# Input projection phase: separate semaphores for the epsilon constant and the gain load

A Trainium2 kernel in raw Bass, reviewed for correctness before it was run.

## The reference

~~~python
import jax, jax.numpy as jnp
from jax import lax
import numpy as np
D_MODEL = 1024
BATCH = 1
SEQ = 2048
DEPTH = 1
DEC_BATCH = 8
DEC_SEQ = 8
PAST_LEN = 8192
PAGE_SIZE = 128
A_HEADS = 8
A_HEAD_DIM = 64
D_A = A_HEADS * A_HEAD_DIM
Q_BLOCK = 128
FORGET_BIAS = 3.0
B_HEADS = 4
B_KEY_DIM = 64
B_VAL_DIM = 128
D_BK = B_HEADS * B_KEY_DIM
D_B = B_HEADS * B_VAL_DIM
GLA_LOW_RANK = 16
GLA_TAU = 16.0
GLA_CHUNK = 64
D_C = D_MODEL // 2
CONV_W = 3
N_BRANCH = 3
EPS = 1e-6
SPLIT_SIZES = (D_A, D_A, D_A, A_HEADS, D_A,
               D_BK, D_BK, D_B, GLA_LOW_RANK, D_B,
               D_C, D_C, D_C, D_C,
               N_BRANCH * D_MODEL)
N_IN = sum(SPLIT_SIZES)
kernel_name = 'hybrid_fox_gla_shortconv_decode_step'
def rms_norm(x, g):
    xf = x.astype(jnp.float32)
    y = xf * lax.rsqrt(jnp.mean(xf * xf, axis=-1, keepdims=True) + EPS) * g.astype(jnp.float32)
    return y.astype(x.dtype)
def split_columns(z):
    idx = [int(i) for i in np.cumsum(SPLIT_SIZES)[:-1]]
    return jnp.split(z, idx, axis=-1)
def fox_attention(q, k, v, fq, fk, q_pos, k_pos):
    bsz, tq, h, dh = q.shape
    blk = min(Q_BLOCK, tq)
    nb = -(-tq // blk)
    pad = nb * blk - tq
    qp = jnp.pad(q, ((0, 0), (0, pad), (0, 0), (0, 0)))
    fqp = jnp.pad(fq, ((0, 0), (0, pad), (0, 0)))
    posp = jnp.pad(q_pos, (0, pad), mode='edge')
    qb = qp.reshape(bsz, nb, blk, h, dh).transpose(1, 0, 2, 3, 4)
    fqb = fqp.reshape(bsz, nb, blk, h).transpose(1, 0, 2, 3)
    pb = posp.reshape(nb, blk)
    fk_t = fk.transpose(0, 2, 1)
    scale = dh ** -0.5
    def one_block(args):
        qi, fi, pi = args
        s = jnp.einsum('bqhd,bkhd->bhqk', qi, k, preferred_element_type=jnp.float32) * scale
        s = s + fi.transpose(0, 2, 1)[..., :, None] - fk_t[..., None, :]
        mask = k_pos[None, :] <= pi[:, None]
        s = jnp.where(mask, s, -jnp.inf)
        p = jax.nn.softmax(s, axis=-1)
        return jnp.einsum('bhqk,bkhd->bqhd', p.astype(v.dtype), v)
    out = lax.map(one_block, (qb, fqb, pb))
    return out.transpose(1, 0, 2, 3, 4).reshape(bsz, nb * blk, h, dh)[:, :tq]
def gla_chunked(q, k, v, log_a, s0):
    bsz, t, h, dk = q.shape
    dv = v.shape[-1]
    c = min(GLA_CHUNK, t)
    n = -(-t // c)
    pad = n * c - t
    def to_chunks(a):
        a = jnp.pad(a.astype(jnp.float32), ((0, 0), (0, pad), (0, 0), (0, 0)))
        return a.reshape(bsz, n, c, h, a.shape[-1]).transpose(1, 0, 3, 2, 4)
    qc = to_chunks(q * (dk ** -0.5))
    kc = to_chunks(k)
    vc = to_chunks(v)
    ac = to_chunks(log_a)
    causal = jnp.tril(jnp.ones((c, c), dtype=bool))
    def step(state, inp):
        qi, ki, vi, ai = inp
        b = jnp.cumsum(ai, axis=2)
        o_inter = jnp.einsum('bhtd,bhde->bhte', qi * jnp.exp(b), state)
        diff = b[:, :, :, None, :] - b[:, :, None, :, :]
        decay = jnp.exp(jnp.where(causal[:, :, None], diff, -jnp.inf))
        att = jnp.einsum('bhtd,bhsd,bhtsd->bhts', qi, ki, decay)
        o = o_inter + jnp.einsum('bhts,bhse->bhte', att, vi)
        b_last = b[:, :, -1:, :]
        new_state = (jnp.exp(b_last[:, :, 0, :])[..., None] * state
                     + jnp.einsum('bhsd,bhse->bhde', ki * jnp.exp(b_last - b), vi))
        return new_state, o
    s_final, oc = lax.scan(step, s0.astype(jnp.float32), (qc, kc, vc, ac))
    o = oc.transpose(1, 0, 3, 2, 4).reshape(bsz, n * c, h, dv)[:, :t]
    return o, s_final
def short_conv(u, buf, w):
    t = u.shape[1]
    ext = jnp.concatenate([buf.astype(u.dtype), u], axis=1)
    y = w[0] * ext[:, 0:t]
    for i in range(1, CONV_W):
        y = y + w[i] * ext[:, i:i + t]
    return y, ext[:, -(CONV_W - 1):]
def hybrid_layer(x, kv_past, gla_state, conv_state, g_norm, w_in, b_forget, w_gla_up, b_gla,
                 g_gla, conv_w, w_branch_a, w_branch_b, w_branch_c, w_out):
    bsz, t, _ = x.shape
    h = rms_norm(x, g_norm)
    z = jnp.einsum('btd,dn->btn', h, w_in)
    (qa, ka, va, fa, ga, qb, kb, vb, lrb, gb, xc, bc, cc, gc, mg) = split_columns(z)
    qa = qa.reshape(bsz, t, A_HEADS, A_HEAD_DIM)
    ka = ka.reshape(bsz, t, A_HEADS, A_HEAD_DIM)
    va = va.reshape(bsz, t, A_HEADS, A_HEAD_DIM)
    logf = jax.nn.log_sigmoid(fa.astype(jnp.float32) + b_forget.astype(jnp.float32))
    if kv_past is None:
        offset = 0
        k_all, v_all, logf_all = ka, va, logf
    else:
        k_past, v_past, logf_past = kv_past
        offset = k_past.shape[1]
        k_all = jnp.concatenate([k_past.astype(ka.dtype), ka], axis=1)
        v_all = jnp.concatenate([v_past.astype(va.dtype), va], axis=1)
        logf_all = jnp.concatenate([logf_past.astype(jnp.float32), logf], axis=1)
    cum_f = jnp.cumsum(logf_all, axis=1)
    q_pos = offset + jnp.arange(t)
    k_pos = jnp.arange(offset + t)
    ya = fox_attention(qa, k_all, v_all, cum_f[:, offset:], cum_f, q_pos, k_pos)
    ya = ya.reshape(bsz, t, D_A) * jax.nn.silu(ga)
    qb = qb.reshape(bsz, t, B_HEADS, B_KEY_DIM)
    kb = kb.reshape(bsz, t, B_HEADS, B_KEY_DIM)
    vb = vb.reshape(bsz, t, B_HEADS, B_VAL_DIM)
    a_logit = jnp.einsum('btr,rk->btk', lrb, w_gla_up) + b_gla
    log_a = (jax.nn.log_sigmoid(a_logit.astype(jnp.float32)) / GLA_TAU).reshape(bsz, t, B_HEADS, B_KEY_DIM)
    ob, gla_new = gla_chunked(qb, kb, vb, log_a, gla_state)
    ob = rms_norm(ob, g_gla.reshape(B_HEADS, B_VAL_DIM)).astype(x.dtype)
    yb = ob.reshape(bsz, t, D_B) * jax.nn.silu(gb)
    u = cc * xc
    yconv, conv_new = short_conv(u, conv_state, conv_w)
    yc = bc * yconv * jax.nn.silu(gc)
    gates = jax.nn.sigmoid(mg.astype(jnp.float32)).astype(x.dtype).reshape(bsz, t, N_BRANCH, D_MODEL)
    merged = (gates[:, :, 0] * jnp.einsum('bte,ed->btd', ya, w_branch_a)
              + gates[:, :, 1] * jnp.einsum('bte,ed->btd', yb, w_branch_b)
              + gates[:, :, 2] * jnp.einsum('bte,ed->btd', yc, w_branch_c))
    out = x + jnp.einsum('btd,de->bte', merged, w_out)
    return out, ka, va, logf, gla_new, conv_new
def setup_inputs(seed: int = 0) -> dict:
    key = jax.random.key(seed)
    ks = jax.random.split(key, 24)
    f32 = jnp.float32
    n_pages = PAST_LEN // PAGE_SIZE
    n_used = DEC_BATCH * n_pages
    n_pool = (n_used * 5) // 4
    def nrm(k, shape, s):
        return jax.random.normal(k, shape, f32) * s
    x_prompt = nrm(ks[0], (BATCH, SEQ, D_MODEL), 1.0)
    x_sample = nrm(ks[1], (DEC_BATCH, DEC_SEQ, D_MODEL), 1.0)
    cache_k = nrm(ks[2], (DEPTH, n_pool, PAGE_SIZE, A_HEADS, A_HEAD_DIM), 1.0)
    cache_v = nrm(ks[3], (DEPTH, n_pool, PAGE_SIZE, A_HEADS, A_HEAD_DIM), 1.0)
    cache_logf = jax.nn.log_sigmoid(FORGET_BIAS + nrm(ks[4], (DEPTH, n_pool, PAGE_SIZE, A_HEADS), 1.0))
    state_gla = nrm(ks[5], (DEPTH, DEC_BATCH, B_HEADS, B_KEY_DIM, B_VAL_DIM), 0.5)
    state_conv = nrm(ks[6], (DEPTH, DEC_BATCH, CONV_W - 1, D_C), 1.0)
    page_table = jax.random.permutation(ks[7], n_pool)[:n_used].reshape(DEC_BATCH, n_pages).astype(jnp.int32)
    g_norm = 1.0 + nrm(ks[8], (DEPTH, D_MODEL), 0.05)
    w_in = nrm(ks[9], (DEPTH, D_MODEL, N_IN), D_MODEL ** -0.5)
    b_forget = FORGET_BIAS + nrm(ks[10], (DEPTH, A_HEADS), 0.1)
    w_gla_up = nrm(ks[11], (DEPTH, GLA_LOW_RANK, D_BK), GLA_LOW_RANK ** -0.5)
    b_gla = nrm(ks[12], (DEPTH, D_BK), 0.01)
    g_gla = 1.0 + nrm(ks[13], (DEPTH, D_B), 0.05)
    conv_w = nrm(ks[14], (DEPTH, CONV_W, D_C), CONV_W ** -0.5)
    w_branch_a = nrm(ks[15], (DEPTH, D_A, D_MODEL), D_A ** -0.5)
    w_branch_b = nrm(ks[16], (DEPTH, D_B, D_MODEL), D_B ** -0.5)
    w_branch_c = nrm(ks[17], (DEPTH, D_C, D_MODEL), D_C ** -0.5)
    w_out = nrm(ks[18], (DEPTH, D_MODEL, D_MODEL), D_MODEL ** -0.5)
    g_final = 1.0 + nrm(ks[19], (D_MODEL,), 0.05)
    return {'x_prompt': x_prompt, 'x_sample': x_sample,
            'cache_k': cache_k, 'cache_v': cache_v, 'cache_logf': cache_logf,
            'state_gla': state_gla, 'state_conv': state_conv, 'page_table': page_table,
            'g_norm': g_norm, 'w_in': w_in, 'b_forget': b_forget, 'w_gla_up': w_gla_up,
            'b_gla': b_gla, 'g_gla': g_gla, 'conv_w': conv_w, 'w_branch_a': w_branch_a,
            'w_branch_b': w_branch_b, 'w_branch_c': w_branch_c, 'w_out': w_out, 'g_final': g_final}
def reference(x_prompt, x_sample, cache_k, cache_v, cache_logf, state_gla, state_conv, page_table,
              g_norm, w_in, b_forget, w_gla_up, b_gla, g_gla, conv_w, w_branch_a, w_branch_b,
              w_branch_c, w_out, g_final):
    n_pages = page_table.shape[1]
    past_len = n_pages * PAGE_SIZE
    bp = x_prompt.shape[0]
    bs = x_sample.shape[0]
    xp, xs = x_prompt, x_sample
    kp_l, vp_l, fp_l, ks_l, vs_l, fs_l = [], [], [], [], [], []
    gp_l, gs_l, cp_l, cs_l = [], [], [], []
    for l in range(DEPTH):
        lw = (g_norm[l], w_in[l], b_forget[l], w_gla_up[l], b_gla[l], g_gla[l], conv_w[l],
              w_branch_a[l], w_branch_b[l], w_branch_c[l], w_out[l])
        gla0 = jnp.zeros((bp, B_HEADS, B_KEY_DIM, B_VAL_DIM), jnp.float32)
        conv0 = jnp.zeros((bp, CONV_W - 1, D_C), xp.dtype)
        xp, kp, vp, fp, gp, cp = hybrid_layer(xp, None, gla0, conv0, *lw)
        k_past = cache_k[l][page_table].reshape(bs, past_len, A_HEADS, A_HEAD_DIM)
        v_past = cache_v[l][page_table].reshape(bs, past_len, A_HEADS, A_HEAD_DIM)
        f_past = cache_logf[l][page_table].reshape(bs, past_len, A_HEADS)
        xs, ksn, vsn, fsn, gsn, csn = hybrid_layer(xs, (k_past, v_past, f_past), state_gla[l], state_conv[l], *lw)
        kp_l.append(kp); vp_l.append(vp); fp_l.append(fp)
        ks_l.append(ksn); vs_l.append(vsn); fs_l.append(fsn)
        gp_l.append(gp); gs_l.append(gsn); cp_l.append(cp); cs_l.append(csn)
    y_prompt = rms_norm(xp, g_final)
    y_sample = rms_norm(xs, g_final)
    return (y_prompt, y_sample,
            jnp.stack(kp_l), jnp.stack(vp_l), jnp.stack(fp_l),
            jnp.stack(ks_l), jnp.stack(vs_l), jnp.stack(fs_l),
            jnp.stack(gp_l), jnp.stack(gs_l),
            jnp.stack(cp_l), jnp.stack(cs_l))
_drawn_inputs = setup_inputs
def setup_inputs(seed=0):
    import zlib
    import numpy as np
    out = dict(_drawn_inputs(seed))
    spreads = {}
    factors = {'cache_logf': 5.088, 'b_gla': 8.0, 'g_gla': 3.897}
    for name, (base, spread) in spreads.items():
        noise = np.random.default_rng([zlib.crc32(name.encode()), seed]).standard_normal(out[name].shape)
        drawn = base * np.exp(spread * noise) if base else spread * noise
        out[name] = __import__('jax').numpy.asarray(drawn.astype(out[name].dtype))
    for name, factor in factors.items():
        out[name] = (out[name] * factor).astype(out[name].dtype)
    return out
~~~

## The kernel before

This version failed with a semaphore race:

~~~text
SemaphoreRace: Activation (I-992) waits for semaphore $102 prj_const_ready >= 16, which can be met by Activation (I-990) (incremented it to 16) and also by Pool (I-57) (incremented it to 32): on hardware the wait may pass after either.
~~~

Parts that the change does not touch are left out, as marked.

~~~python
from contextlib import ExitStack
import concourse.bass as bass
from concourse import mybir
from concourse.alu_op_type import AluOpType as ALU
ACT = mybir.ActivationFunctionType
AX = mybir.AxisListType
F32 = mybir.dt.float32
F32R = mybir.dt.float32r
BF16 = mybir.dt.bfloat16
I32 = mybir.dt.int32
P = 128
D_MODEL = 1024
KC = D_MODEL // P
SEQ, DEC_BATCH, DEC_SEQ = 2048, 8, 8
PAST_LEN, PAGE = 8192, 128
N_PAGES = PAST_LEN // PAGE
CHUNK_PAGES = 4
CHUNKS = N_PAGES // CHUNK_PAGES
HEADS, HEAD_DIM = 8, 64
D_A = HEADS * HEAD_DIM
B_HEADS, B_KEY, B_VAL = 4, 64, 128
D_BK, D_B = B_HEADS * B_KEY, B_HEADS * B_VAL
LOW_RANK, GLA_TAU = 16, 16.0
D_C = D_MODEL // 2
CONV_W = 3
EPS = 1e-6
SAMPLE = DEC_BATCH * DEC_SEQ
PROMPT_TILES = SEQ // P
TILES = PROMPT_TILES + 1
ROWS = TILES * P
BLK = 512
Z_QA, Z_KA, Z_VA, Z_GA, Z_QKB, Z_VB, Z_GB, Z_XC, Z_BC, Z_CC, Z_GC, Z_MG = range(12)
N_BLOCKS = Z_MG + 3 * D_MODEL // BLK
TABLES = "natural_log_exp_and_others"
TAIL = HEADS + LOW_RANK
class Pool:
    def __init__(self, nc, stack, phase):
        self.nc, self.stack, self.phase = nc, stack, phase
        self.used = []
        stack.callback(self.clear)
    def clear(self):
        self.nc.clear_and_free_semaphores(self.used)
        self.nc.all_engine_barrier()
    def sb(self, name, shape, dt=F32):
        return self.stack.enter_context(self.nc.sbuf_tensor(f"{self.phase}_{name}", shape, dt))
    def ps(self, name, shape, dt=F32):
        return self.stack.enter_context(self.nc.psum_tensor(f"{self.phase}_{name}", shape, dt))
    def sem(self, name):
        self.used.append(self.nc.alloc_semaphore(f"{self.phase}_{name}"))
        return self.used[-1]
    def sems(self, name, n):
        return [self.sem(f"{name}{i}") for i in range(n)]
def make_identity(pool, ident, zeroed, ready):
    pool.memset(ident[:], 0.0).then_inc(zeroed, 1)
    pool.wait_ge(zeroed, 1)
    pool.affine_select(out=ident[:], in_=ident[:], compare_op=ALU.not_equal, fill=1.0, base=0,
                       pattern=[[-1, P]], channel_multiplier=1).then_inc(ready, 1)
def project(nc, x_all, g_norm, w_main, w_tail, z, tail_t, kv_out):
    W_RING, RAW, Z_RING, PS_RING = 9, 4, 3, 4
    LAST = TILES - 1
    w_view = w_main.rearrange("(k p) (b n) -> b k p n", p=P, n=BLK)
    TAIL_TILES = [range(0, 4), range(4, 8), range(8, 11), range(11, 14), range(14, 17)]
    SLICES = [(0, k) for k in range(KC)] + [("tail", 0)] + [(b, k) for b in range(1, N_BLOCKS) for k in range(KC)]
    SLICE_OF = {x: s for s, x in enumerate(SLICES)}
    UNITS = [(0, t) for t in range(TILES)] + [("tail", m) for m in range(len(TAIL_TILES))] + \
            [(b, t) for b in range(1, N_BLOCKS) for t in range(TILES)]
    UNIT_OF = {x: u for u, x in enumerate(UNITS)}
    def stores(x):
        return 2 if x[0] in (Z_KA, Z_VA) else 1
    STORED = [16 * sum(stores(x) for x in UNITS[u % Z_RING:u + 1:Z_RING]) for u in range(len(UNITS))]
    with ExitStack() as stack:
        m = Pool(nc, stack, "prj")
        ident = m.sb("ident", [P, P])
        gain = m.sb("gain", [P, D_MODEL])
        x_in = m.sb("x_in", [P, 2, D_MODEL])
        junk = m.sb("junk", [P, D_MODEL])
        sumsq = m.sb("sumsq", [P, TILES])
        log_ms = m.sb("log_ms", [P, TILES])
        rstd = m.sb("rstd", [P, TILES])
        eps = m.sb("eps", [P, 1])
        h_hi = m.sb("h_hi", [P, TILES, KC, P], F32R)
        h_lo = m.sb("h_lo", [P, TILES, KC, P], F32R)
        w_raw = m.sb("w_raw", [P, RAW, BLK])
        w_hi = m.sb("w_hi", [P, W_RING, BLK], F32R)
        w_lo = m.sb("w_lo", [P, W_RING, BLK], F32R)
        z_sb = m.sb("z_sb", [P, Z_RING, BLK])
        z_ps = m.ps("z_ps", [P, PS_RING, BLK])
        t_ps = m.ps("t_ps", [P, 2, 2, BLK])
        zeroed, ident_ready, const_ready = m.sem("zeroed"), m.sem("ident_ready"), m.sem("const_ready")
        x_loaded = m.sems("x_loaded", 2)
        squared, logged, rstd_ready = m.sem("squared"), m.sem("logged"), m.sem("rstd_ready")
        x_ready, turned = m.sem("x_ready"), m.sem("turned")
        hi_ready, lo_ready = m.sem("hi_ready"), m.sem("lo_ready")
        w_loaded = m.sems("w_loaded", RAW)
        whi_ready, wlo_ready, w_free = m.sem("whi_ready"), m.sem("wlo_ready"), m.sem("w_free")
        z_done, z_ready = m.sem("z_done"), m.sem("z_ready")
        z_stored = m.sems("z_stored", Z_RING)
        block = stack.enter_context(nc.Block())
        def columns(s):
            return KC * TAIL if SLICES[s][0] == "tail" else BLK
        def shape(x):
            b, t = x
            return (TAIL, len(TAIL_TILES[t]) * P) if b == "tail" else (P, BLK)
        def wait_slice_free(eng, b, k):
            if b == "tail":
                eng.wait_ge(z_done, UNIT_OF["tail", len(TAIL_TILES) - 1] + 1)
            elif k == KC - 1:
                eng.wait_ge(z_done, UNIT_OF[b, LAST] + 1)
            else:
                eng.wait_ge(w_free, b * (KC - 1) + k + 1)
        @block.gpsimd
        def _(pool):
            make_identity(pool, ident, zeroed, ident_ready)
            pool.memset(eps[:], EPS).then_inc(const_ready, 16)
        @block.sync
        def _(sp):
            def load_x(t):
                if t >= 2:
                    sp.wait_ge(turned, t - 1)
                sp.dma_start(x_in[:, t % 2], x_all[t * P:(t + 1) * P, :]).then_inc(x_loaded[t % 2], 16)
            def load_w(s):
                if s >= len(SLICES):
                    return
                if s >= RAW:
                    sp.wait_ge(wlo_ready, s - RAW + 1)
                if SLICES[s][0] == "tail":
                    dst = w_raw[:, s % RAW, 0:KC * TAIL].rearrange("p (k n) -> p k n", n=TAIL)
                    sp.dma_start(dst, w_tail.rearrange("(k p) n -> p k n", p=P)).then_inc(w_loaded[s % RAW], 16)
                else:
                    b, k = SLICES[s]
                    sp.dma_start(w_raw[:, s % RAW], w_view[b, k]).then_inc(w_loaded[s % RAW], 16)
            def store(b, t):
                u = UNIT_OF[b, t]
                slot = u % Z_RING
                sp.wait_ge(z_ready, u + 1)
                if b == "tail":
                    tiles = TAIL_TILES[t]
                    rows, cols = shape((b, t))
                    dst = tail_t[:, tiles[0] * P:(tiles[-1] + 1) * P]
                    sp.dma_start(dst, z_sb[0:rows, slot, 0:cols]).then_inc(z_stored[slot], 16)
                    return
                sp.dma_start(z[b, t * P:(t + 1) * P, :], z_sb[:, slot]).then_inc(z_stored[slot], 16)
                if b in (Z_KA, Z_VA):
                    prompt, sample = kv_out[b]
                    if t < LAST:
                        dst = prompt.rearrange("l n t h d -> (l n t) (h d)")[t * P:(t + 1) * P, :]
                        sp.dma_start(dst, z_sb[:, slot]).then_inc(z_stored[slot], 16)
                    else:
                        dst = sample.rearrange("l n t h d -> (l n t) (h d)")
                        sp.dma_start(dst, z_sb[0:SAMPLE, slot]).then_inc(z_stored[slot], 16)
            load_x(0)
            for s in range(2):
                load_w(s)
            load_x(1)
            for s in range(2, 9):
                load_w(s)
            load_x(2)
            for t in range(TILES):
                if t + 3 < TILES:
                    load_x(t + 3)
                if t == 1:
                    for s in range(9, 13):
                        load_w(s)
                store(0, t)
            for i in range(len(TAIL_TILES)):
                store("tail", i)
            for b in range(1, N_BLOCKS):
                first = SLICE_OF[b, 0]
                for t in range(TILES):
                    if t == 0:
                        for s in range(first + 4, first + KC + 1):
                            load_w(s)
                    store(b, t)
                    if t == 0:
                        for s in range(first + KC + 1, first + KC + 4):
                            load_w(s)
            for slot in range(Z_RING):
                sp.wait_ge(z_stored[slot], max(x for u, x in enumerate(STORED) if u % Z_RING == slot))
        @block.scalar
        def _(act):
            act.preload_act_table_set(TABLES)
            act.dma_start(gain[:], g_norm.rearrange("l n -> (l n)").partition_broadcast(P)).then_inc(const_ready, 16)
            act.wait_ge(const_ready, 16)
            def stats(t):
                act.wait_ge(x_loaded[t % 2], 16 * (t // 2 + 1))
                act.activation(junk[:], x_in[:, t % 2], ACT.Square, accum_out=sumsq[:, t:t + 1]).then_inc(squared, 1)
                act.wait_ge(squared, t + 1)
                act.activation(log_ms[:, t:t + 1], sumsq[:, t:t + 1], ACT.Ln, bias=eps[:, 0:1], scale=1.0 / D_MODEL).then_inc(logged, 1)
                act.wait_ge(logged, t + 1)
                act.activation(rstd[:, t:t + 1], log_ms[:, t:t + 1], ACT.Exp, scale=-0.5).then_inc(rstd_ready, 1)
            def high(t):
                act.wait_ge(turned, t + 1)
                act.copy(h_hi[:, t], t_ps[:, t % 2].rearrange("p a (b c) -> p (a b) c", c=P)).then_inc(hi_ready, 1)
            def split(s):
                if s >= len(SLICES):
                    return
                act.wait_ge(w_loaded[s % RAW], 16 * (s // RAW + 1))
                if s >= W_RING:
                    wait_slice_free(act, *SLICES[s - W_RING])
                act.copy(w_hi[:, s % W_RING, 0:columns(s)], w_raw[:, s % RAW, 0:columns(s)]).then_inc(whi_ready, 1)
            def evict(b, t):
                u = UNIT_OF[b, t]
                rows, cols = shape((b, t))
                act.wait_ge(z_done, u + 1)
                if u >= Z_RING:
                    act.wait_ge(z_stored[u % Z_RING], STORED[u - Z_RING])
                act.copy(z_sb[0:rows, u % Z_RING, 0:cols], z_ps[0:rows, u % PS_RING, 0:cols]).then_inc(z_ready, 1)
            stats(0)
            for s in range(2):
                split(s)
            stats(1)
            high(0)
            for s in range(2, 9):
                split(s)
            high(1)
            stats(2)
            for t in range(TILES):
                if t + 3 < TILES:
                    stats(t + 3)
                if t == LAST:
                    for k in range(KC):
                        split(SLICE_OF[1, k])
                evict(0, t)
                if t + 2 < TILES:
                    high(t + 2)
            for i in range(len(TAIL_TILES)):
                evict("tail", i)
            for b in range(1, N_BLOCKS):
                first = SLICE_OF[b, 0] + KC
                for t in range(TILES):
                    if t == LAST:
                        for k in range(1, KC):
                            split(first + k)
                    evict(b, t)
                    if t == 0:
                        split(first)
        @block.vector
        def _(dve):
            dve.wait_ge(const_ready, 32)
            def normalise(t):
                dve.wait_ge(rstd_ready, t + 1)
                dve.scalar_tensor_tensor(out=x_in[:, t % 2], in0=x_in[:, t % 2], scalar=rstd[:, t:t + 1],
                                         in1=gain[:], op0=ALU.mult, op1=ALU.mult).then_inc(x_ready, 1)
            def low(t):
                dve.wait_ge(hi_ready, t + 1)
                dve.tensor_tensor(h_lo[:, t], t_ps[:, t % 2].rearrange("p a (b c) -> p (a b) c", c=P),
                                  h_hi[:, t].bitcast(F32), ALU.subtract).then_inc(lo_ready, 1)
            def split(s):
                dve.wait_ge(whi_ready, s + 1)
                dve.tensor_tensor(w_lo[:, s % W_RING, 0:columns(s)], w_raw[:, s % RAW, 0:columns(s)],
                                  w_hi[:, s % W_RING, 0:columns(s)].bitcast(F32), ALU.subtract).then_inc(wlo_ready, 1)
            normalise(0)
            for s in range(2):
                split(s)
            normalise(1)
            low(0)
            for s in range(2, 9):
                split(s)
            low(1)
            normalise(2)
            for t in range(TILES):
                if t + 3 < TILES:
                    normalise(t + 3)
                if t + 2 < TILES:
                    low(t + 2)
            for s in range(9, len(SLICES)):
                split(s)
        @block.tensor
        def _(pe):
            pe.wait_ge(ident_ready, 1)
            def turn(t):
                pe.wait_ge(x_ready, t + 1)
                if t >= 2:
                    pe.wait_ge(lo_ready, t - 1)
                for k in range(KC):
                    mm = pe.transpose(t_ps[:, t % 2, k // 4, (k % 4) * P:(k % 4 + 1) * P],
                                      x_in[:, t % 2, k * P:(k + 1) * P], ident[:])
                mm.then_inc(turned, 1)
            def unit(b, t):
                u = UNIT_OF[b, t]
                if u >= PS_RING:
                    pe.wait_ge(z_ready, u - PS_RING + 1)
                out = z_ps[:, u % PS_RING]
                for k in range(KC):
                    s = SLICE_OF[b, k]
                    hi, lo = w_hi[:, s % W_RING], w_lo[:, s % W_RING]
                    if t == 0:
                        pe.wait_ge(wlo_ready, s + 1)
                    pe.matmul(out, h_hi[:, t, k], hi, start=(k == 0), stop=False)
                    pe.matmul(out, h_hi[:, t, k], lo, start=False, stop=False)
                    mm = pe.matmul(out, h_lo[:, t, k], hi, start=False, stop=(k == KC - 1))
                    if k == KC - 1:
                        mm.then_inc(z_done, 1)
                    elif t == LAST:
                        mm.then_inc(w_free, 1)
            def tail_unit(i):
                u = UNIT_OF["tail", i]
                s = SLICE_OF["tail", 0]
                tiles = slice(TAIL_TILES[i][0], TAIL_TILES[i][-1] + 1)
                rows, cols = shape(("tail", i))
                pe.wait_ge(z_ready, u - PS_RING + 1)
                pe.wait_ge(wlo_ready, s + 1)
                out = z_ps[0:rows, u % PS_RING, 0:cols]
                for k in range(KC):
                    at = slice(k * TAIL, (k + 1) * TAIL)
                    hi, lo = w_hi[:, s % W_RING, at], w_lo[:, s % W_RING, at]
                    pe.matmul(out, hi, h_hi[:, tiles, k], start=(k == 0), stop=False)
                    pe.matmul(out, lo, h_hi[:, tiles, k], start=False, stop=False)
                    mm = pe.matmul(out, hi, h_lo[:, tiles, k], start=False, stop=(k == KC - 1))
                mm.then_inc(z_done, 1)
            turn(0)
            turn(1)
            for t in range(TILES):
                pe.wait_ge(lo_ready, t + 1)
                unit(0, t)
                if t + 2 < TILES:
                    turn(t + 2)
            for i in range(len(TAIL_TILES)):
                tail_unit(i)
            for b in range(1, N_BLOCKS):
                for t in range(TILES):
                    unit(b, t)
def forget_gates(nc, tail_t, b_forget, logf, decay_key, logf_prompt, logf_sample):
    with ExitStack() as stack:
        m = Pool(nc, stack, "fg")
        N = TILES * HEADS
        NP = PROMPT_TILES * HEADS
        logits_t = m.sb("logits_t", [HEADS, ROWS])
        ident = m.sb("ident", [P, P])
        bias = m.sb("bias", [P, HEADS])
        x = m.sb("x", [P, TILES, HEADS])
        mag = m.sb("mag", [P, N])
        e = m.sb("e", [P, N])
        soft = m.sb("soft", [P, N])
        low = m.sb("low", [P, N])
        lf = m.sb("lf", [P, TILES, HEADS])
        before = m.sb("before", [P, TILES, HEADS])
        ones = m.sb("ones", [P, P])
        upto = m.sb("upto", [P, P])
        neg = m.sb("neg", [P, NP])
        hi = m.sb("hi", [P, NP], F32R)
        lo = m.sb("lo", [P, NP])
        cum = m.ps("cum", [P, BLK])
        logits = m.ps("logits", [P, BLK])
        loaded, consts, v, s = m.sem("loaded"), m.sem("consts"), m.sem("vector_step"), m.sem("scalar_step")
        summed, stored, turned = m.sem("summed"), m.sem("stored"), m.sem("turned")
        ident_zeroed, ident_ready = m.sem("ident_zeroed"), m.sem("ident_ready")
        block = stack.enter_context(nc.Block())
        @block.sync
        def _(sp):
            sp.dma_start(logits_t[:], tail_t[0:HEADS, :]).then_inc(loaded, 16)
            sp.dma_start(bias[:], b_forget.rearrange("l n -> (l n)").partition_broadcast(P)).then_inc(loaded, 16)
            sp.wait_ge(v, 3)
            sp.dma_start(logf.rearrange("(t p) h -> p t h", p=P), lf[:]).then_inc(stored, 16)
            sp.dma_start(logf_prompt.rearrange("l b (t p) h -> p (l b t) h", p=P), lf[:, 0:PROMPT_TILES]).then_inc(stored, 16)
            sp.dma_start(logf_sample.rearrange("l b s h -> (l b s) h"), lf[0:SAMPLE, PROMPT_TILES]).then_inc(stored, 16)
            sp.wait_ge(v, 6 + HEADS)
            for part, src in enumerate((hi[:].bitcast(F32), lo[:])):
                sp.dma_start(decay_key[part], src).then_inc(stored, 16)
            sp.wait_ge(stored, 16 * 5)
        @block.gpsimd
        def _(pool):
            make_identity(pool, ident, ident_zeroed, ident_ready)
            pool.memset(ones[:], 1.0).then_inc(consts, 1)
            pool.wait_ge(consts, 1)
            pool.affine_select(out=upto[:], in_=ones[:], compare_op=ALU.is_ge, fill=0.0, base=0,
                               pattern=[[1, P]], channel_multiplier=-1).then_inc(consts, 1)
        @block.scalar
        def _(act):
            act.preload_act_table_set(TABLES)
            act.wait_ge(v, 1)
            act.activation(mag[:], x[:].rearrange("p t h -> p (t h)"), ACT.Abs).then_inc(s, 1)
            act.wait_ge(s, 1)
            act.activation(e[:], mag[:], ACT.Exp, scale=-1.0).then_inc(s, 1)
            act.wait_ge(s, 2)
            act.activation(soft[:], e[:], ACT.Ln, bias=1.0).then_inc(s, 1)
        @block.vector
        def _(dve):
            dve.wait_ge(loaded, 32)
            dve.wait_ge(turned, 1)
            dve.tensor_tensor(x[:], logits[:, 0:N].rearrange("p (t h) -> p t h", h=HEADS), bias[:].unsqueeze(1).broadcast_to([P, TILES, HEADS]), ALU.add).then_inc(v, 1)
            dve.wait_ge(v, 1)
            dve.tensor_scalar(low[:], x[:].rearrange("p t h -> p (t h)"), 0.0, None, ALU.min).then_inc(v, 1)
            dve.wait_ge(v, 2)
# ... lines 385 to 398 left out
        def _(pe):
            pe.wait_ge(ident_ready, 1)
            pe.wait_ge(loaded, 32)
            for t in range(TILES):
# ... lines 403 to 411 left out
def gla_decay(nc, tail_t, w_up, b_gla, gla_cum):
    PAIRS = B_HEADS // 2
    COLS = [(c, min(BLK, ROWS - c)) for c in range(0, ROWS, BLK)]
# ... lines 415 to 481 left out
def linear_attention(nc, z, gla_cum, state_gla, o_gla, gla_prompt, gla_sample):
    PAIRS = B_HEADS // 2
    CH = P
    HALVES = [CH >> (i + 1) for i in range(7)]
    S_HALVES = [h for h in HALVES if 2 * h <= DEC_SEQ]
    RING = 3
    PS_RING = 3
    INV_TAU = 1.0 / GLA_TAU
    with ExitStack() as stack:
# ... lines 491 to 519 left out
        s_ps = m.ps("s_ps", [P, 2, BLK])
        consts, zeroed, filled = m.sem("consts"), m.sem("zeroed"), m.sem("filled")
        qkv_loaded = m.sems("qkv_loaded", 2)
        state_loaded = m.sem("state_loaded")
# ... lines 524 to 537 left out
        L = len(HALVES)
        U = L + 1
        D = L + 1
        LAST = PROMPT_TILES
        N_CONST = 2 * L + 3
# ... lines 543 to 589 left out
        def _(pool):
            make_identity(pool, ident, zeroed, zeroed)
            pool.memset(ones_i[:], 1.0).then_inc(zeroed, 1)
            pool.wait_ge(zeroed, 3)
            for i, h in enumerate(HALVES):
                k = CH // (2 * h)
                mk = masks[:, i].rearrange("p (k a) -> p k a", a=2 * h)[:, :, h:2 * h]
                pool.memset(masks[:, i], 0.0).then_inc(zeroed, 1)
                pool.wait_ge(zeroed, 4 + i)
                pool.affine_select(out=mk, in_=ones_i[:].rearrange("p (k a) -> p k a", a=2 * h)[:, :, h:2 * h],
                                   compare_op=ALU.is_ge, fill=0.0, base=0, pattern=[[-2 * h, k], [0, h]],
# ... lines 601 to 802 left out
def attend_prompt(nc, z, decay_key, y_a):
    T = PROMPT_TILES
    AUG = HEAD_DIM + 3
    QG = 4
    GROUPS = T // QG
    NEG = -1.0e30
    MAX_UNITS = [[(i, c) for i in range(QG * g, QG * (g + 1)) for c in range(g + 1)] for g in range(GROUPS)]
    MAX_OF = {u: n for n, u in enumerate(u for us in MAX_UNITS for u in us)}
    FIN = [(g, j) for g in range(GROUPS) for j in range(QG * (g + 1))]
    N_MAX, N_FIN = len(MAX_OF), len(FIN)
    FIN_END = [sum(QG * (x + 1) for x in range(g + 1)) for g in range(GROUPS)]
    LAG = 2
    P_RING = 4
    TURNS = 3 * GROUPS
# ... lines 817 to 1090 left out
def page_decay(nc, cache_logf, page_table, logf, decay_past, decay_new):
    GROUPS = DEC_BATCH * N_PAGES // P
    SEQS = P // N_PAGES
    with ExitStack() as stack:
# ... lines 1095 to 1112 left out
        SCANS = HEADS * GROUPS
        PER = 4
# ... lines 1115 to 1187 left out
def attend_sample(nc, z, cache_k, cache_v, page_table, decay_past, decay_new, y_a):
    CP = CHUNK_PAGES
    CK = CP * PAGE
    PAIRS = HEADS // 2
    R = HEADS * DEC_SEQ
    KEYS = PAST_LEN + SAMPLE
    NEG = -1.0e30
    with ExitStack() as stack:
# ... lines 1196 to 1244 left out
        made = m.sem("made")
        zeroed = m.sem("zeroed")
        lift_ready = m.sem("lift_ready")
        pre_turned, pre_scalar, pre_vector = m.sem("pre_turned"), m.sem("pre_scalar"), m.sem("pre_vector")
# ... lines 1249 to 1270 left out
        W = CHUNKS + 1
        MADE = 15
        ZEROED = 6
        PLACED = 6 * PAIRS
# ... lines 1275 to 1310 left out
        def _(sp):
# ... lines 1312 to 1345 left out
            ALL = DEC_BATCH * CHUNKS
# ... lines 1347 to 1362 left out
        def _(pool):
# ... lines 1364 to 1386 left out
            assert count[0] == MADE
            pool.wait_ge(zeroed, ZEROED)
            pool.wait_ge(pre_vector, 2)
            class PoolPart(Part):
# ... lines 1391 to 1414 left out
        def _(act):
# ... lines 1416 to 1422 left out
            act.copy(mask[:].rearrange("p n t -> p (n t)"), o_ps[:, 0]).then_inc(mask_ready, 1)
            act.wait_ge(zeroed, ZEROED)
            act.wait_ge(dn_loaded, 16)
            act.copy(addend_n[0:2 * HEADS], dn_raw[:]).then_inc(dn_placed, 1)
# ... lines 1427 to 1503 left out
        def _(dve):
            dve.memset(scores[:, 0:2 * PAIRS * P], 0.0).then_inc(zeroed, 1)
            dve.wait_ge(zeroed, 1)
            for x in (q_both[:].rearrange("p a b c -> p (a b c)"), q_high[:].rearrange("p a b c -> p (a b c)"),
                      addend[:].rearrange("p a b -> p (a b)"), addend_n[:], p_high[:].rearrange("p a b c -> p (a b c)")):
                dve.tensor_copy(x, scores[:, 0:x.shape[1]]).then_inc(zeroed, 1)
            dve.wait_ge(made, MADE)
            dve.tensor_copy(lift_r[:], lift[:]).then_inc(lift_ready, 1)
# ... lines 1512 to 1522 left out
            dve.wait_ge(mask_ready, 1)
            dve.wait_ge(zeroed, ZEROED)
            class VectorPart(Part):
                def low_keys(self, n, c, slot, j):
# ... lines 1527 to 1586 left out
        def _(pe):
# ... lines 1588 to 1595 left out
            pe.wait_ge(pre_vector, 5)
            pe.wait_ge(zeroed, ZEROED)
            pe.wait_ge(lift_ready, 1)
            pe.wait_ge(mask_ready, 1)
# ... lines 1600 to 1689 left out
def conv_inputs(nc, z, state_conv, ext_prompt, ext_sample, conv_prompt, conv_sample):
    HALO = CONV_W - 1
    PER = SEQ // P
    PART = PER // 4
    with ExitStack() as stack:
# ... lines 1695 to 1700 left out
        sample_loaded = m.sem("sample_loaded")
        zeroed = m.sem("zeroed")
        product = m.sem("product")
        ext_stored, state_stored = m.sem("ext_stored"), m.sem("state_stored")
# ... lines 1705 to 1708 left out
        def _(sp):
# ... lines 1710 to 1715 left out
            for i, b in enumerate((Z_CC, Z_XC)):
                sp.dma_start(sample[:, i], z[b, own, :]).then_inc(sample_loaded, 16)
            sp.wait_ge(zeroed, 1)
            sp.dma_start(ext_prompt[0:HALO], zeros[:]).then_inc(ext_stored, 16)
            body = ext_prompt[HALO:HALO + SEQ].rearrange("(p t) n -> p t n", p=P)
# ... lines 1721 to 1732 left out
        def _(dve):
            dve.memset(zeros[:], 0.0).then_inc(zeroed, 1)
            for i in range(4):
                part = slice(i * PART, (i + 1) * PART)
# ... lines 1737 to 1752 left out
def merge_branches(nc, z, y_a, o_gla, ext_prompt, ext_sample, g_gla, conv_w, branches, merged_out):
    CH = D_A // P
    UNITS = 3
    IN = 9
    EXT = 6
    NH = D_MODEL // BLK
    with ExitStack() as stack:
        m = Pool(nc, stack, "mb")
        ident = m.sb("ident", [P, P])
        eps = m.sb("eps", [P, 1])
        w_hi = m.sb("w_hi", [P, UNITS, CH, D_MODEL], F32R)
        w_lo = m.sb("w_lo", [P, UNITS, CH, D_MODEL], F32R)
        taps = m.sb("taps", [P, CONV_W, D_C])
        gain = m.sb("gain", [P, D_B])
        inp = m.sb("inp", [P, 2, IN, BLK])
        mg = m.sb("mg", [P, 2, UNITS, D_MODEL])
# ... lines 1769 to 1780 left out
        acc = m.ps("acc", [P, UNITS, NH, BLK])
        zeroed, ident_ready, const_ready = m.sem("zeroed"), m.sem("ident_ready"), m.sem("const_ready")
        w_loaded, whi_ready, wlo_ready = m.sems("w_loaded", 2), m.sem("whi_ready"), m.sem("wlo_ready")
        loaded, mg_loaded = m.sems("loaded", 2), m.sems("mg_loaded", 2 * UNITS)
# ... lines 1785 to 1798 left out
        CONV_STEPS = 2 * CONV_W - 1
        Y_STEPS = 3
        @block.sync
        def _(sp):
# ... lines 1803 to 1814 left out
            def load_mg(t, par, i):
                wait_from(sp, gated_done, t * UNITS + (i + 1 - 2 * UNITS))
                src = z[Z_MG + NH * i:Z_MG + NH * (i + 1), bass.ds(t * P, P), :].rearrange("b p n -> p b n")
                sp.dma_start(mg[:, par, i].rearrange("p (h n) -> p h n", n=BLK), src).then_inc(mg_loaded[UNITS * par + i], 16)
            sp.dma_start(gain[:], g_gla.rearrange("l n -> (l n)").partition_broadcast(P)).then_inc(const_ready, 16)
            sp.dma_start(taps[:], conv_w.rearrange("l w c -> (l w) c").partition_broadcast(P)).then_inc(const_ready, 16)
            load(0, 0)
            for par in range(2):
# ... lines 1823 to 1852 left out
        def _(pool):
            make_identity(pool, ident, zeroed, ident_ready)
            pool.memset(eps[:], EPS).then_inc(const_ready, 16)
            pool.wait_ge(const_ready, 48)
            def convolve(t, par):
                pool.wait_ge(loaded[par], (t - par) * (8 * IN) + 16 * IN)
# ... lines 1859 to 1880 left out
        def _(act):
            act.preload_act_table_set(TABLES)
            act.wait_ge(const_ready, 48)
            SIGMOIDS = 2 * (1 + UNITS)
            def sigmoid(before, out, x, ready):
# ... lines 1886 to 1890 left out
            def gate_exps(t, par):
# ... lines 1892 to 1897 left out
                act.wait_ge(squared, t * B_HEADS + B_HEADS)
                act.activation(log_ms[:, par], sumsq[:, par], ACT.Ln, bias=eps[:, 0:1], scale=1.0 / B_VAL).then_inc(logged, 1)
                act.wait_ge(logged, t + 1)
                act.activation(rstd[:, par], log_ms[:, par], ACT.Exp, scale=-0.5).then_inc(rstd_ready, 1)
# ... lines 1902 to 1928 left out
        def _(dve):
            dve.wait_ge(const_ready, 48)
            def make_y(t, par, i):
                at = t * Y_STEPS
# ... lines 1933 to 1938 left out
                elif i == 1:
                    dve.wait_ge(rstd_ready, t + 1)
                    for h in range(B_HEADS):
                        c = slice(h * B_VAL, (h + 1) * B_VAL)
                        last = dve.scalar_tensor_tensor(out=inp[:, par, 1, c], in0=inp[:, par, 1, c], scalar=rstd[:, par, h:h + 1],
                                                        in1=gain[:, c], op0=ALU.mult, op1=ALU.mult)
                    last.then_inc(stepped, 1)
                    dve.wait_ge(stepped, at + 2)
# ... lines 1947 to 1981 left out
        def _(pe):
            pe.wait_ge(ident_ready, 1)
            def turn(u, slot, par, i):
                pe.wait_ge(y_ready, u + 1)
# ... lines 1986 to 2006 left out
def project_out(nc, x_all, merged, w_out, g_final, y_prompt, y_sample):
    NH = D_MODEL // BLK
    with ExitStack() as stack:
        m = Pool(nc, stack, "po")
        ident = m.sb("ident", [P, P])
        eps = m.sb("eps", [P, 1])
        gain = m.sb("gain", [P, D_MODEL])
        w_hi = m.sb("w_hi", [P, KC, D_MODEL], F32R)
        w_lo = m.sb("w_lo", [P, KC, D_MODEL], F32R)
# ... lines 2016 to 2025 left out
        acc = m.ps("acc", [P, 2, D_MODEL])
        zeroed, ident_ready, const_ready = m.sem("zeroed"), m.sem("ident_ready"), m.sem("const_ready")
        w_loaded, whi_ready, wlo_ready = m.sem("w_loaded"), m.sem("whi_ready"), m.sem("wlo_ready")
        m_loaded, x_loaded = m.sems("m_loaded", 2), m.sems("x_loaded", 2)
# ... lines 2030 to 2036 left out
        def _(sp):
            sp.dma_start(gain[:], g_final.partition_broadcast(P)).then_inc(const_ready, 16)
            def load(t, par):
                n = SAMPLE if is_last(t) else P
# ... lines 2041 to 2067 left out
        def _(pool):
            make_identity(pool, ident, zeroed, ident_ready)
            pool.memset(eps[:], EPS).then_inc(const_ready, 16)
        @block.scalar
        def _(act):
            act.preload_act_table_set(TABLES)
            act.wait_ge(const_ready, 32)
            def high(t, par):
                act.wait_ge(turned, t + 1)
# ... lines 2077 to 2083 left out
            def step(t, par):
# ... lines 2085 to 2088 left out
                act.wait_ge(squared, t + 1)
                act.activation(log_ms[:, par:par + 1], sumsq[:, par:par + 1], ACT.Ln, bias=eps[:, 0:1], scale=1.0 / D_MODEL).then_inc(logged, 1)
                act.wait_ge(logged, t + 1)
                wait_from(act, y_ready, t - 1)
# ... lines 2093 to 2095 left out
        def _(dve):
            dve.wait_ge(const_ready, 32)
            def low(t, par):
                dve.wait_ge(hi_ready, t + 1)
# ... lines 2100 to 2105 left out
            def finish(t, par):
                dve.wait_ge(rstd_ready, t + 1)
                wait_from(dve, stored[par], (t - par) * 8)
                dve.scalar_tensor_tensor(out=y[:, par], in0=out[:, par], scalar=rstd[:, par:par + 1], in1=gain[:],
                                         op0=ALU.mult, op1=ALU.mult).then_inc(y_ready, 1)
            def step(t, par):
# ... lines 2112 to 2120 left out
        def _(pe):
            pe.wait_ge(ident_ready, 1)
            def turn(t, par):
                pe.wait_ge(m_loaded[par], (t - par) * 8 + 16)
# ... lines 2125 to 2142 left out
def build(nc, a, o):
    def scratch(name, shape):
        return nc.dram_tensor(name, shape, F32, kind="Internal").ap()
# ... lines 2146 to 2156 left out
    merged = scratch("merged_scratch", [ROWS, D_MODEL])
    project(nc, a["x_all"], a["g_norm"], a["w_main"], a["w_tail"], z, tail_t,
            {Z_KA: (o["k_prompt"], o["k_sample"]), Z_VA: (o["v_prompt"], o["v_sample"])})
    forget_gates(nc, tail_t, a["b_forget"], logf, decay_key, o["logf_prompt"], o["logf_sample"])
# ... lines 2161 to 2183 left out
INPUTS = ("x_all", "w_main", "w_tail", "cache_k", "cache_v", "cache_logf", "state_gla", "state_conv", "page_table",
          "g_norm", "b_forget", "w_gla_up", "b_gla", "g_gla", "conv_w", "w_branch_a", "w_branch_b", "w_branch_c",
          "w_out", "g_final")
OUTPUTS = {
# ... lines 2188 to 2194 left out
def kernel(**inputs):
# ... lines 2196 to 2200 left out
    a = {name: nc.dram_tensor(f"in_{name}_dram", arrays[name].shape, mybir.dt.from_np(arrays[name].dtype),
                              kind="ExternalInput").ap() for name in INPUTS}
    o = {name: nc.dram_tensor(f"out_{i}_dram", shape, F32, kind="ExternalOutput").ap()
# ... lines 2204 to 2208 left out
~~~

## The change

The projection phase normalises 17 row tiles, splits activations and weights into high and low float32r parts, and multiplies them against a ring of weight slices. The shared `const_ready` semaphore becomes two. `eps_ready` counts the Pool memset that ScalarE needs for its `Ln` bias, and `gain_loaded` counts the DMA that VectorE needs before normalising. Each wait then has a single producer, and ScalarE can begin its statistics without waiting for the gain.

~~~diff
--- before.py
+++ after.py
@@ -85,9 +85,10 @@
         w_lo = m.sb("w_lo", [P, W_RING, BLK], F32R)
         z_sb = m.sb("z_sb", [P, Z_RING, BLK])
         z_ps = m.ps("z_ps", [P, PS_RING, BLK])
         t_ps = m.ps("t_ps", [P, 2, 2, BLK])
-        zeroed, ident_ready, const_ready = m.sem("zeroed"), m.sem("ident_ready"), m.sem("const_ready")
+        zeroed, ident_ready = m.sem("zeroed"), m.sem("ident_ready")
+        eps_ready, gain_loaded = m.sem("eps_ready"), m.sem("gain_loaded")
         x_loaded = m.sems("x_loaded", 2)
         squared, logged, rstd_ready = m.sem("squared"), m.sem("logged"), m.sem("rstd_ready")
         x_ready, turned = m.sem("x_ready"), m.sem("turned")
         hi_ready, lo_ready = m.sem("hi_ready"), m.sem("lo_ready")
@@ -110,9 +111,9 @@
                 eng.wait_ge(w_free, b * (KC - 1) + k + 1)
         @block.gpsimd
         def _(pool):
             make_identity(pool, ident, zeroed, ident_ready)
-            pool.memset(eps[:], EPS).then_inc(const_ready, 16)
+            pool.memset(eps[:], EPS).then_inc(eps_ready, 1)
         @block.sync
         def _(sp):
             def load_x(t):
                 if t >= 2:
@@ -178,10 +179,10 @@
                 sp.wait_ge(z_stored[slot], max(x for u, x in enumerate(STORED) if u % Z_RING == slot))
         @block.scalar
         def _(act):
             act.preload_act_table_set(TABLES)
-            act.dma_start(gain[:], g_norm.rearrange("l n -> (l n)").partition_broadcast(P)).then_inc(const_ready, 16)
-            act.wait_ge(const_ready, 16)
+            act.dma_start(gain[:], g_norm.rearrange("l n -> (l n)").partition_broadcast(P)).then_inc(gain_loaded, 16)
+            act.wait_ge(eps_ready, 1)
             def stats(t):
                 act.wait_ge(x_loaded[t % 2], 16 * (t // 2 + 1))
                 act.activation(junk[:], x_in[:, t % 2], ACT.Square, accum_out=sumsq[:, t:t + 1]).then_inc(squared, 1)
                 act.wait_ge(squared, t + 1)
@@ -235,9 +236,9 @@
                     if t == 0:
                         split(first)
         @block.vector
         def _(dve):
-            dve.wait_ge(const_ready, 32)
+            dve.wait_ge(gain_loaded, 16)
             def normalise(t):
                 dve.wait_ge(rstd_ready, t + 1)
                 dve.scalar_tensor_tensor(out=x_in[:, t % 2], in0=x_in[:, t % 2], scalar=rstd[:, t:t + 1],
                                          in1=gain[:], op0=ALU.mult, op1=ALU.mult).then_inc(x_ready, 1)
~~~

## The check

The check is the build for the chip, then a run in the instruction-level simulator with its race detector on. The run must end, and the outputs must be finite and agree with the reference within bounds. The ways it can end:

A. it passes
B. a data race: two accesses to the same memory (SBUF, PSUM or DRAM) that nothing orders, a PSUM bank conflict among them
C. a semaphore race: a wait that different increments can meet, or an increment or clear that is not ordered with a wait and can change what the wait sees
D. deadlock or hang: instructions wait on each other for ever, whether the build finds the cycle, the simulator stops, or the run times out
E. NaN or inf turns up in an output or on the way
F. wrong values: finite, but they differ from the reference by more than the check allows
G. a read of memory that was never written or still holds another tile's data, or an access out of bounds
H. the build refuses the kernel: no space, an operand or instruction that the hardware rules do not allow, or a check of the builder such as low-precision accumulation
I. the chip stops the program with an error

## The review, before the run

**Changed semaphores.** `eps_ready` has one increment, the Pool memset, and one waiter, `act.wait_ge(eps_ready, 1)`, ahead of every `Ln` that reads `eps`. `gain_loaded` receives 16 from one DMA. Its only waiter is `dve.wait_ge(gain_loaded, 16)`, ahead of every read of `gain`. No reader of either tensor is left uncovered, so the reported race is closed. In the later phases shown, `const_ready` is always waited at its full total (48 or 32), which is unambiguous.

**x ring.** `load_x(t)` waits `turned >= t - 1`, so `turn(t-2)` has finished reading the slot. The chain `x_loaded`, `squared`, `logged`, `rstd_ready`, `x_ready`, `turned` orders Square, the in-place normalise and the transposes. Safe.

**PSUM.** `z_ps` and `t_ps` take four banks each. `unit` waits `z_ready >= u - 3`, and `turn(t)` waits `lo_ready >= t - 1`, after both readers. Safe.

**Weight buffers.** `load_w(s)` waits `wlo_ready >= s - 3`, which covers the ScalarE and VectorE reads of `w_raw`. `w_hi` and `w_lo` reuse waits on `w_free` or `z_done`, counted on the last matmul that reads the slice. No data race.

**z_sb.** `evict` waits for the cumulative `STORED[u - Z_RING]`. That sum includes both stores of a K or V unit, so no partial count can satisfy it.

**SBUF.** The two `h` tensors take 136 KiB and the total is about 203 KiB per partition, under the roughly 208 KiB usable. The change adds no tile.

**Program order of SP against ScalarE.** This deserves the least trust. Each engine runs its own stream in order, so a blocked wait holds everything behind it.

Slices 0–7 belong to block 0, slice 8 is the tail and slices 9–16 are block 1. SP issues slices 0–8 in the prologue and 9–12 at `t == 1` (`for s in range(9, 13)`). Slice 13 is first issued by `range(first + 4, first + KC + 1)` with `b = 1`, `first = 9`. That comes after `store(0, 16)` and all five tail stores.

`store(0, 16)` begins with `sp.wait_ge(z_ready, u + 1)`, which is `z_ready >= 17`. The only instruction that takes `z_ready` from 16 to 17 is ScalarE's `evict(0, 16)`.

ScalarE at `t == LAST` runs `for k in range(KC): split(SLICE_OF[1, k])` before `evict(0, t)`. That is slices 9–16:

- Slices 9–12 proceed: their loads landed and `w_free` reaches 4 during `unit(0, 16)`.
- `split(13)` waits `w_loaded[1] >= 16 * (13 // 4 + 1) = 64`. Slot 1 has received slices 1, 5 and 9, which is 48. The missing 16 is `load_w(13)`.

So ScalarE waits for `load_w(13)`, SP cannot reach it until `evict(0, 16)`, and that eviction sits behind `split(13)` on ScalarE. The cycle is closed.

The other engines give no way out. VectorE stops in `split(13)` on `whi_ready >= 14`. TensorE finishes `unit(0, 16)` and tail units 0–2, then stops at tail unit 3 (u = 20) on `z_ready >= 17`. Pool has finished. The Trainium skill's "Debugging Trainium Hangs" names an unsatisfiable set of semaphore waits as a cause of such a stall.

The same shape recurs in later blocks: ScalarE wants slices 1–7 of the next block before `evict(b, LAST)`, while SP has issued only its slices 0–3. With `RAW = 4`, the loads of slices 4–7 would have to precede `store(b, LAST)`.

The earlier race report does not contradict this. It concerned a wait at the start of the phase, long before tile 16, so that run need not have reached the cycle.

**Numerics and uninitialised reads.** Nothing suspicious appears before the stall: `eps`, `ident` and `gain` are written before use, and each `h` tile is complete before its matmul.

Chances: A 3%, B 1%, C 2%, D 91%, E 0.5%, F 1%, G 0.5%, H 0.5%, I 0.5%.

Forecast: D

## The result

The version deadlocked.

~~~text
DeadlockException: Deadlock detected!
simulate(): machine quiescent with 17 timeline(s) still parked — deadlock:
  core 0 I-10443: parked on SemWait { wait: SyncWait { sync_type: semaphore, id: 96, ant_name: Some("barrier_Pool_Activation_PE_DVE_SP_gather"), wait_mode: sem_ge_imm, wait_value: Some(4), wait_reg: None }, receive_overhead_ns: 8 }
  core 0 I-1204: parked on SemWait { wait: SyncWait { sync_type: semaphore, id: 114, ant_name: Some("prj_w_loaded1"), wait_mode: sem_ge_imm, wait_value: Some(64), wait_reg: None }, receive_overhead_ns: 4 }
  core 0 I-147: parked on SemWait { wait: SyncWait { sync_type: semaphore, id: 121, ant_name: Some("prj_z_ready"), wait_mode: sem_ge_imm, wait_value: Some(17), wait_reg: None }, receive_overhead_ns: 0 }
  core 0 I-2507: parked on SemWait { wait: SyncWait { sync_type: semaphore, id: 117, ant_name: Some("prj_whi_ready"), wait_mode: sem_ge_imm, wait_value: Some(14), wait_reg: None }, receive_overhead_ns: 7 }
  core 0 I-2509: parked on DeviceAcquire { device: Engine { engine: DVE, component: WAIT_STAGE }, role: OTHER, parts: DeviceParts { mask: 65535, mode: 0 } }
  core 0 I-2511: parked on DeviceAcquire { device: Engine { engine: DVE, component: WAIT_STAGE }, role: OTHER, parts: DeviceParts { mask: 65535, mode: 0 } }
  core 0 I-2513: parked on DeviceAcquire { device: Engine { engine: DVE, component: WAIT_STAGE }, role: OTHER, parts: DeviceParts { mask: 65535, mode: 0 } }
  core 0 I-2515: parked on DeviceAcquire { device: Engine { engine: DVE, component: WAIT_STAGE }, role: OTHER, parts: DeviceParts { mask: 65535, mode: 0 } }
  core 0 I-2517: parked on DeviceAcquire { device: Engine { engine: DVE, component: WAIT_STAGE }, role: OTHER, parts: DeviceParts { mask: 65535, mode: 0 } }
  core 0 I-2519: parked on DeviceAcquire { device: Engine { engine: DVE, component: WAIT_STAGE }, role: OTHER, parts: DeviceParts { mask: 65535, mode: 0 } }
  core 0 I-2521: parked on DeviceAcquire { device: Engine { engine: DVE, component: WAIT_STAGE }, role: OTHER, parts: DeviceParts { mask: 65535, mode: 0 } }
  core 0 I-2523: parked on DeviceAcquire { device: Engine { engine: DVE, component: WAIT_STAGE }, role: OTHER, parts: DeviceParts { mask: 65535, mode: 0 } }
  core 0 I-2531: parked on DeviceAcquire { device: Engine { engine: DVE, component: ISSUE_QUEUE }, role: OTHER, parts: DeviceParts { mask: 65535, mode: 0 } }
  core 0 I-3450: parked on SemWait { wait: SyncWait { sync_type: semaphore, id: 121, ant_name: Some("prj_z_ready"), wait_mode: sem_ge_imm, wait_value: Some
~~~

## The repair

A later version passed the same check. Against the failing version:

~~~diff
--- before.py
+++ after.py
@@ -156,31 +156,38 @@
             for s in range(2, 9):
                 load_w(s)
             load_x(2)
             for t in range(TILES):
                 if t + 3 < TILES:
                     load_x(t + 3)
                 if t == 1:
                     for s in range(9, 13):
                         load_w(s)
+                if t == LAST:
+                    for s in range(13, 17):
+                        load_w(s)
                 store(0, t)
+            for s in range(17, 21):
+                load_w(s)
             for i in range(len(TAIL_TILES)):
                 store("tail", i)
             for b in range(1, N_BLOCKS):
                 first = SLICE_OF[b, 0]
                 for t in range(TILES):
-                    if t == 0:
-                        for s in range(first + 4, first + KC + 1):
+                    if t == LAST:
+                        for s in range(first + KC + 5, first + KC + 9):
                             load_w(s)
                     store(b, t)
+                    if t == LAST:
+                        for s in range(first + KC + 9, first + KC + 12):
+                            load_w(s)
                     if t == 0:
-                        for s in range(first + KC + 1, first + KC + 4):
-                            load_w(s)
+                        load_w(first + 12)
             for slot in range(Z_RING):
                 sp.wait_ge(z_stored[slot], max(x for u, x in enumerate(STORED) if u % Z_RING == slot))
         @block.scalar
         def _(act):
             act.preload_act_table_set(TABLES)
             act.dma_start(gain[:], g_norm.rearrange("l n -> (l n)").partition_broadcast(P)).then_inc(gain_loaded, 16)
             act.wait_ge(eps_ready, 1)
             def stats(t):
                 act.wait_ge(x_loaded[t % 2], 16 * (t // 2 + 1))
~~~

## Which parts matter

Each of these was run through the same check:

- only the part of the repair at lines 165 to 166 (from `store(0, t)`) of the failing version: failed with a data race ("RaceCondition: Single-core race (core 0) / WRITE(prj_w_raw) without proper synchronization with prior op WRITE(prj_w_raw) that updates prj_w_loaded1 to 80, but this WRITE only waited on prj_w_loaded1 >= 64. Both are SDMA packets (numbered per (queue, engine) ring, over the whole run, in the order their producers registered them): prior is packets on HWDGE queue of SP (qSPDynamicHW) engines 0,1,2,3,4,5,6,7,8,9,10,11,12,13,14,15 (#51 on engine 0); current is packets on HWDGE queue of SP (qSPDynamicHW) engines 0,1,2,3,4,5,6,7,8,9,10,11,12,13,14,15 (#60 on e")
- only the part of the repair at lines 171 to 177 (from `if t == 0:`) of the failing version: deadlocked, as before

## Why

The fault is a mismatch between the order of instructions on SP and on ScalarE. Each of the two runs its own stream in order.

**ScalarE.** In the block 0 loop at `t == LAST`, the lines `for k in range(KC): split(SLICE_OF[1, k])` split slices 9 to 16. `evict(0, t)` comes after them. `split(13)` first waits `w_loaded[1] >= 16 * (13 // 4 + 1)`, which is 64. Slices 1, 5 and 9 used that slot and give 48, so only `load_w(13)` can supply the rest.

**SP.** `load_w` is issued for slices 0 to 8 in the prologue and for 9 to 12 at `t == 1`. Slice 13 comes from `for s in range(first + 4, first + KC + 1)` with `b = 1`, `first = 9`. That line stands after `store(0, 16)` and the five tail stores. `store(0, 16)` waits `z_ready >= 17`, and the 17th increment is `evict(0, 16)`.

So ScalarE, ahead of its eviction, waits for a load that SP places after a store. SP, at that store, waits for the eviction. Nothing else holds `load_w(13)` back: its own wait is `wlo_ready >= 10`, which `split(9)` on VectorE meets.

The message agrees. `prj_w_loaded1` at 64 is `split(13)` on ScalarE, and `prj_z_ready` at 17 fits `store(0, 16)`. `prj_whi_ready` at 14 is VectorE's `split(13)`. A second wait on `prj_z_ready` is cut off before its value. By count TensorE stops at tail unit 3 (u = 20), which also needs 17.

**Repair.** The lines `if t == LAST: for s in range(13, 17): load_w(s)` before `store(0, t)` break this cycle. The next lines load 17 to 20 ahead of the tail stores. The rewritten block loop then keeps SP ahead. For `b = 1` it loads 21 after `store(1, 0)` and 22 to 25 before `store(1, LAST)`, while ScalarE needs slices up to 24 before `evict(1, LAST)`. No wait was weakened, so the repair cures the ordering rather than silencing the check.

**Part runs.**

- The insertions alone got past the cycle and failed with a race on `w_raw`. The old block loop still issues 13 to 20 a second time. Load 17 is the fifth on slot 1 and takes `prj_w_loaded1` to 80. The second `load_w(13)` writes the same slot, ordered only after 64. The ring numbers fit. If SP's DMAs are counted from 0, one number each, 17 x loads, 17 weight loads and 17 stores make load 17 number 51. Three more loads and five tail stores make the second `load_w(13)` number 60.
- The block loop alone deadlocked as before. In that version slices 13 to 20 are not loaded anywhere.

Both parts are therefore needed together.

**What has nothing to do with it.** The `eps_ready` and `gain_loaded` lines are outside the cycle. They removed the early semaphore race, and the run then reached code unchanged by the diff.

**Not settled.** No run separates the insertion of 13 to 16 from that of 17 to 20. By counting, the failing version would meet the same cycle in later blocks: at `b = 1` ScalarE needs `load_w(21)` before `evict(1, LAST)`, while SP issues it after `store(1, LAST)`. This was not run, because each run shown stopped earlier or had the whole repair.

## On a chip

Yes, the kernel would hang on a chip: the cycle follows from the order of the code on two in-order engines and does not depend on timing. The Trainium skill's "Debugging Trainium Hangs" lists semaphore waits that can never be met as a cause of kernel hangs; no chip run is shown.

## The review in hindsight

The review was right, in letter and in place. The deciding step was to list which slices SP issues before `store(0, 16)` (0 to 12) and set that against what ScalarE splits at `t == LAST` before `evict(0, 16)` (9 to 16). It then worked out the two waits as numbers, `w_loaded[1] >= 64` against 48 received, and `z_ready >= 17` against 16. Both values appear in the tool text, as does its `whi_ready >= 14` for VectorE.

It also did not let the earlier race report count as evidence for the later code, since that race lay at the start of the phase. Its remark that slices 4 to 7 of the next block would have to be loaded before `store(b, LAST)` matches what the repair does. No real flaw shows. The recurrence in later blocks, which it stated as fact, was not reached by any run shown.

## What to carry to other kernels

When a change removes an early failure, everything after that point may never have run, so trace the unchanged code too. For two in-order engines that feed each other, list what each issues before its blocking wait: a load that a consumer needs before its eviction must stand ahead of any store on the same engine that waits for that eviction. Check this at block boundaries, where prefetch of the next block meets the last eviction of the current one. When loads are moved earlier, remove the old copies, or the ring slot may be written again without order, as the first part run showed.
